# A change to a kernel

A Trainium2 kernel in raw Bass. Each change is traced through the code before it is run; then its result is given, and at the end why.

## The inputs

From the reference program:

~~~python
D_MODEL = 1024
BATCH = 1
SEQ = 512
DEPTH = 2
GRID_W = 64
CTX_LEN = 256
MLA_HEADS = 8
MLA_NOPE = 64
MLA_ROPE = 32
MLA_V = 64
MLA_QK = MLA_NOPE + MLA_ROPE
MLA_WIDTH = MLA_HEADS * MLA_V
Q_RANK = 256
KV_RANK = 128
SC_WIDTH = 256
SC_K = 3
CF_WIDTH = 256
CF_K = 31
D_MIX = MLA_WIDTH + SC_WIDTH + CF_WIDTH
IN_SPLITS = (Q_RANK, KV_RANK, MLA_ROPE, MLA_WIDTH, SC_WIDTH, SC_WIDTH, SC_WIDTH, SC_WIDTH, 2 * CF_WIDTH, CF_WIDTH)
D_IN = Q_RANK + KV_RANK + MLA_ROPE + MLA_WIDTH + 4 * SC_WIDTH + 3 * CF_WIDTH
ROPE_THETA = 10000.0
Q_BLOCK = 128
EPS = 1e-6
LN_EPS = 1e-5
DEPTH_2 = 1
HEAD_DIM = 64
N_HEADS_DIL = 8
N_HEADS_FOX = 8
D_DIL = N_HEADS_DIL * HEAD_DIM
D_FOX = N_HEADS_FOX * HEAD_DIM
D_MIX_2 = D_DIL + D_FOX
D_IN_2 = 3 * D_DIL + 3 * D_FOX + N_HEADS_FOX
DILATED_BRANCHES = ((128, 1), (512, 4), (2048, 16))
SEG = 128
BLOCK_Q = 128
N_BUCKETS = 32
MAX_DISTANCE = 2048
N_GROUPS = 4
EXPERTS_PER_GROUP = 8
N_EXPERTS = N_GROUPS * EXPERTS_PER_GROUP
D_EXPERT = 256
def setup_inputs(seed=0):
    out = dict(first_inputs(seed))
    for name, value in second_inputs(seed + 1).items():
        if name != "x":
            out[name + "_2"] = value
    return out
def setup_inputs(seed=0):
    import zlib
    import numpy as np
    out = dict(_drawn_inputs(seed))
    spreads = {}
    factors = {'q_norm_w': 8.0,
     'kv_norm_w': 5.466,
     'q_head_norm_w': 8.0,
     'k_head_norm_w': 8.0,
     'cf_conv_b': 3.1,
     'cf_ln_w': 4.962,
     'cf_ln_b': 4.354,
     'cf_pw_b': 3.43,
     'out_norm_dil_2': 4.054,
     'out_norm_fox_2': 3.52,
     'ffn_norm_2': 3.076,
     'b_router_group_2': 8.0,
     'b_router_expert_2': 8.0,
     'final_norm_2': 2.739}
    for name, (base, spread) in spreads.items():
        noise = np.random.default_rng([zlib.crc32(name.encode()), seed]).standard_normal(out[name].shape)
        drawn = base * np.exp(spread * noise) if base else spread * noise
        out[name] = __import__('jax').numpy.asarray(drawn.astype(out[name].dtype))
    for name, factor in factors.items():
        out[name] = (out[name] * factor).astype(out[name].dtype)
    return out
~~~

## The kernel

This version passes the check below. Parts that the changes do not touch are left out, as marked.

~~~python
from contextlib import ExitStack
import numpy as np
import concourse.bass as bass
from concourse import mybir
F32 = mybir.dt.float32
F32R = mybir.dt.float32r
I32 = mybir.dt.int32
U32 = mybir.dt.uint32
ACT = mybir.ActivationFunctionType
ALU = mybir.AluOpType
AX = mybir.AxisListType
NX = 512
# ... lines 13 to 15 left out
KT = 8
# ... lines 17 to 41 left out
N_W = W_2 + 24 + KT
# ... lines 43 to 75 left out
class Marks:
    def __init__(self, K, engine):
        self.counts, self.engine, self.n, self.apart, self.passed, self.newest = K.counts, engine, {}, {}, {}, None
# ... lines 79 to 82 left out
    def up(self, name, *key):
        base = name.split(".")[0]
        sem = f"{self.engine}_{FAMILY.get(base, base)}"
        count = self._count(sem, (name, *key), 1)
        if base not in ("hi", "lo"):
            self.newest = (sem, count)
        return self.counts.sem(sem), 1
# ... lines 90 to 131 left out
        place, before = self.places.pop(0)
# ... lines 133 to 137 left out
        place, before = self.hold(*event)
# ... lines 139 to 145 left out
    def add(self, steps, rate, wait=0):
# ... lines 147 to 186 left out
def small(K, name, l, n, i=0, cols=1):
    at = SMALL[name] + n * l + i
    return K.small[:, at:at + cols]
def setup(K, nc):
# ... lines 191 to 203 left out
    for l, a in ((0, 0), (1, 50)):
        nt = 6 if l == 0 else 4
# ... lines 206 to 240 left out
    K.place_of = plan(items, 16512, 229344)
# ... lines 242 to 246 left out
    K.sb = sb
    K.ident, K.ones, K.four = sb("ident", [128, 128]), sb("ones", [128, 128]), sb("four", [128, 32])
    K.ctab, K.stab = sb("ctab", [128, 4, 32]), sb("stab", [128, 4, 32])
    K.small, K.c2T, K.nhalf = sb("small", [128, SMALL["n"]]), sb("c2T", [128, KT, 32]), sb("nhalf", [128, 16])
    K.mod = sb("mod", [128, 2, 4, KT, 2])
    K.rope_w, K.rope_t = sb("rope_w", [128, 4, 32]), sb("rope_t", [128, 4, 4, 32])
    K.stat, K.modrow, K.small2 = sb("stat", [128, 256]), sb("modrow", [128, 512]), sb("small2", [128, SMALL2["n"]])
    K.xc = sb("xc", [128, KT, NT])
    K.wq = [sb(f"wmod0_{i}", [128, KT, 512], F32, *(("wgate2", 16384 * i - 16384) if i else ("wmod0", 0))) for i in range(3)]
    K.wg = [sb(f"wgate_{i}", [128, 2, 1024], F32, "wgate" if i < 2 else "wgate2", 8192 * (i % 2 if i < 2 else i - 2)) for i in range(6)]
    K.mod_jobs = [(l, part, c) for l, part in ((0, 2), (1, 0), (1, 1), (1, 2)) for c in range(4)]
    K.h = {(l, v): [sb(f"h{c}{p}{l}", [128, KT, n], F32R) for p in "hl"] for l in range(2) for v, (c, n) in enumerate((("x", NX), ("c", NC)))}
    K.h[2, 0] = [sb("hh2", [128, KT, NX], F32R), sb("hl2", [128, KT, NX], F32R)]
    K.acc = {(0, 0): sb("acc", [128, NX]), (0, 1): sb("accc", [128, NC])}
    for i in range(2):
        K.acc[1, i] = sb(f"acc_{i}", [128, 256], F32, "acc2", 1024 * i)
    K.x1, K.xc1 = sb("x1", [128, KT, NX]), sb("xc1", [128, KT, NC])
    K.xr = [sb(f"xr_{i}", [128, NX], F32, "xr", 4 * NX * i) for i in range(3)]
    K.tmp = {s: [sb(f"tmp{s}_{i}", [128, 816], F32, f"tmp{s}", 3264 * i) for i in range(5)] for s in "ace"}
    K.tmp["f"] = [sb(f"tmpf_{i}", [128, 512], F32, "tmpf", 2048 * i) for i in range(4)]
    K.raw = [sb(f"raw{i}", [128, 1024], F32, "raw", 4096 * i) for i in range(2)]
    weights(K)
    K.y = {}
# ... lines 270 to 278 left out
    K.psum = nc_psum
def weights(K):
    sb = K.sb
    ring = [[sb(f"w{p}{i}", [128, 1024], F32R, f"w{p}", 4096 * i) for i in range(2)] for p in ("hi", "lo")]
    K.hi, K.lo, K.w_free = [None] * N_W, [None] * N_W, [None] * N_W
# ... lines 284 to 297 left out
    before = [[[], []], [[], []]]
    for i in range(N_W):
        if i in own:
            where, n, skip, free = own[i]
            K.w_free[i] = [free, free]
            K.hi[i], K.lo[i] = (sb(f"{where}{n}{p}", [128, 1024], F32R, where, skip + 4096 * j) for j, p in enumerate("hl"))
# ... lines 304 to 306 left out
    K.lo_on_dve = (44, 45, 46, 51, 53, 55, 57) + tuple(range(58, 69)) + (83, 85, 87)
    d = K.d
    K.w_src = []
# ... lines 310 to 316 left out
def ahead(S, tiles, n=2 * N_W):
    for _ in range(n):
        if S.done < 2 * min(tiles, S.limit):
            S.split(S.done // 2, halves_of(S.done // 2)[S.done % 2])
            S.done += 1
def splits_act(S):
    K, e, q = S.K, S.e, S.q
# ... lines 324 to 329 left out
    K, e, q = S.K, S.e, S.q
# ... lines 331 to 338 left out
    K, e, q = S.K, S.e, S.q
# ... lines 340 to 350 left out
def sums_pe(S, s, before, src, event, nt, ready, first=True, done=True):
    K, e, q = S.K, S.e, S.q
    for i in range(nt):
        for w in q(*ready, ("ones",), *before):
            e.wait_ge(*w)
        m = e.matmul(s[:, i:i + 1], src[:, 128 * i:128 * i + 128], K.ones[:, 0:1], start=first and i == 0, stop=done, skip_group_check=True)
        if i == nt - 1:
            m.then_inc(*q.up(*event))
def mean_dve(S, s, ms, d, eps, ready, event):
    e, q = S.e, S.q
    for w in q(*ready):
        e.wait_ge(*w)
    e.tensor_scalar(ms, s, 1.0 / d, eps, ALU.mult, ALU.add).then_inc(*q.up(*event))
def root_pool(S, ms, rstd, n, ready, event):
    K, e, q = S.K, S.e, S.q
# ... lines 366 to 392 stand in the diff
    columns(0)
    mod0(3)
    ahead(S, 3)
    gates(0, 1)
    h(0)
    for c in range(4):
        if c == 3:
            ahead(S, 4)
# ... lines 401 to 412 left out
    K, e, q, d = S.K, S.e, S.q, S.K.d
# ... lines 414 to 427 left out
    head_walk(S, mod0=mod0, gates=gates)
def gate_load(S, j, ready):
    K, e, q = S.K, S.e, S.q
# ... lines 431 to 433 left out
    for w in q(*ready):
# ... lines 435 to 437 left out
def head_pe(S):
    K, e, q = S.K, S.e, S.q
    K.px = Ring(K.bank, [K.psum[:, 2048:3072], K.psum[:, 3072:4096]])
    K.ps_wide = [K.psum[:, 0:1024], K.psum[:, 1024:2048]]
    K.ps = Ring(K.bank, K.ps_wide)
    rows = {}
    def sums():
        s, before = K.px.take("mean", "x0")
        sums_pe(S, s, before, K.tmp["a"][0], ("ssq", "x0"), 6, [("sums", KT - 1)])
    def quarter(c):
        s, before = rows[c] = K.px.take("columns", c)
        for k in range(KT):
            for j in range(4):
                for w in q(("c2",), ("mod0", c), *before):
                    e.wait_ge(*w)
                m = e.matmul(s[32 * j:32 * j + 32, 0:128], K.c2T[:, k, :], K.wq[c % 3][:, k, 128 * j:128 * j + 128],
                             start=k == 0, stop=k == KT - 1, skip_group_check=True)
                if k == KT - 1 and j == 3:
# ... lines 456 to 462 stand in the diff
            e.wait_ge(*w)
        e.transpose(rows[c][0][:, 512:640], K.modrow[:, 0:128], K.ident[:, :]).then_inc(*q.up("turned0", c))
        if c == 0:
            K.head.append(K.px.hold("ev", 0, 2))
    def product(c, i):
        s, before = K.head[i]
        for k in (2 * c, 2 * c + 1):
            for part, x in (("hi", 0), ("lo", 0), ("hi", 1)):
                a = (K.hi if part == "hi" else K.lo)[i][:, 128 * k:128 * k + 128]
                for v, (o, n) in enumerate(segments(0)):
                    for w in q((part, i, k // 4), (("hh", "hl")[x], 0, v, k), *before):
# ... lines 474 to 480 left out
    head_walk(S, sums=sums, spread=spread, quarter=quarter, columns=columns, product=product)
def head_act(S):
    K, e, q = S.K, S.e, S.q
    tmp = K.tmp["a"]
    e.dma_start(K.ident[:, :], K.d["ident"]).then_inc(*q.land("ident"))
# ... lines 486 to 488 left out
    def sums():
        for k in range(KT):
            for w in q(("xc", k // 2), *([("sums", k - 4)] if k > 4 else [])):
# ... lines 492 to 498 left out
    def spread():
        for w in q(("spread", "x0", 5), ("sums", 6)):
# ... lines 501 to 508 left out
    head_walk(S, sums=sums, quarter=quarter, spread=spread, h=h)
def head_dve(S):
    K, e, q = S.K, S.e, S.q
    tmp, mod = K.tmp["a"], K.mod
    e.memset(K.ones[:, :], 1.0).then_inc(*q.up("ones"))
    e.memset(K.nhalf[:, :], -0.5).then_inc(*q.up("nhalf"))
    e.memset(K.c2T[:, :, :], 0.0).then_inc(*q.up("c2zero"))
    def sums():
        for k in range(1, KT):
            for w in q(("xsq", 0), ("xsq", k), *([("sums", k - 1)] if k > 1 else [])):
                e.wait_ge(*w)
# ... lines 520 to 526 stand in the diff
        k = slice(2 * c, 2 * c + 2)
        b = [small(K, "b_mod", 0, 24, 8 * part + 2 * c, 2).unsqueeze(2).to_broadcast([128, 2, 2]) for part in range(2)]
        nw = small(K, "norm_w", 0, 8, 2 * c, 2).unsqueeze(2).to_broadcast([128, 2, 2])
        for w in q(("turned0", c), ("small",)):
            e.wait_ge(*w)
        e.tensor_tensor(mod[:, 0, 1, k, :], view[:, 2:4, 0:2], b[1], ALU.add).then_inc(*q.up("scale0", c))
# ... lines 533 to 536 left out
    def h(c):
        for k in (2 * c, 2 * c + 1):
            t = tmp[(3, 4, 0)[k % 3]]
            for v, (o, n) in enumerate(segments(0)):
                for w in q(("scale", c), ("xc", k // 2), ("rb",), *([("hh", 0, v, k - 3), ("hl", 0, v, k - 3)] if k > 2 else [("sums", 7)])):
                    e.wait_ge(*w)
                e.scalar_tensor_tensor(t[:, o:o + n], K.xc[:, k, o:o + n], K.mod[:, 0, 1, k, v:v + 1], tmp[2][:, o:o + n], ALU.mult, ALU.mult).then_inc(*q.up("scaled", v, k))
        for k in (2 * c, 2 * c + 1):
            t = tmp[(3, 4, 0)[k % 3]]
            for v, (o, n) in enumerate(segments(0)):
# ... lines 547 to 549 left out
                e.scalar_tensor_tensor(lo[:, k, :], t[:, o:o + n], K.mod[:, 0, 0, k, v:v + 1], hi[:, k, :].bitcast(F32), ALU.add, ALU.subtract).then_inc(*q.up("hl", 0, v, k))
    head_walk(S, sums=sums, spread=spread, columns=columns, h=h)
def head_pool(S):
    K, e, q = S.K, S.e, S.q
    def sums():
        root_pool(S, K.stat[:, 0:6], K.stat[:, 8:14], 6, [("mean", "x0")], ("root", "x0"))
    head_walk(S, sums=sums)
# ... lines 557 to 562 left out
def layer_buffers(K, l):
    sb = lambda name, shape, dt=F32: K.sb(name + str(l), shape, dt)
    n_own, nt_q = layer_sizes(l)
    B = Ctx()
    B.wuq, B.wukv, B.pw, B.wkr = sb("wuq", [128, 2, 768]), sb("wukv", [128, 1024]), sb("pw", [128, 2, 256]), sb("wkr", [128, KT, 32])
    B.cqw, B.krT, B.krN = sb("cqw", [128, 3, NT]), sb("krT", [128, NT]), sb("krN", [128, 6, 32])
    B.glu, B.z = sb("glu", [128, 2, 828]), sb("z", [128, 2, 798])
    B.scp, B.scz = sb("scp", [128, 2, 772]), sb("scz", [128, 772])
    B.gate_a, B.gate_c = sb("ga", [128, 4, n_own]), sb("gc", [128, 2, n_own])
    B.qN, B.kN, B.vN = sb("qN", [128, nt_q, HEADS, QK]), sb("kN", [128, 6, HEADS, QK]), sb("vN", [128, 6, 512])
    B.tmp = K.tmp["a" if l == 0 else "c"]
    return B
def layer_walk(S, l, loads=nothing, mod=None, ctx_h=None, qkv=None, norm=None, conv=None, product=None, kr_product=nothing,
               kr_turn=nothing, sums=nothing, evict=nothing, pad=nothing, head=HEAD):
    w0, side = W_IN[l], S.side
    head = HEAD if l == 0 else 0
    S.limit = W_OUT[l] + 2
    if l and ctx_h:
        side.add(ctx_h, 1)
    ahead(S, w0 + head + 2)
# ... lines 583 to 586 left out
    def beside(at):
        for j in range(KT // 2):
            side.gap()
            if j % 2:
                ahead(S, w0 + at + 3, 1)
    for at, (name, i) in enumerate(TILES):
# ... lines 593 to 605 left out
        if at >= head:
            ahead(S, w0 + at + 2)
            (product or beside)(at)
            for which in later:
                sums(which)
# ... lines 611 to 625 left out
    K, e, q, d = S.K, S.e, S.q, S.K.d
    B = layer_buffers(K, l)
# ... lines 628 to 646 left out
    layer_walk(S, l, loads=loads, mod=mod(), head=HEAD)
def layer_pe(S, l):
    K, e, q = S.K, S.e, S.q
    B = layer_buffers(K, l)
    n_own, nt_q = layer_sizes(l)
    w0 = W_IN[l]
    everything = [(0, NX), (NX, NC)]
    def mod():
        for n, (_, _, c) in enumerate(K.mod_jobs):
# ... lines 656 to 667 left out
            if c == 3:
                for r in range(4):
                    for w in q(("modrow", n // 4)):
                        e.wait_ge(*w)
                    m = e.transpose(s[:, 512 + 128 * r:640 + 128 * r], K.modrow[:, 128 * r:128 * r + 128], K.ident[:, :])
# ... lines 673 to 677 left out
    def three(s, before, cols, m, part_of, ready, event, half_event=None):
        for k in range(KT):
            for part, x in ((0, 0), (0, 1), (1, 0)):
                a = part_of(part, k)
                for v, (o, n) in enumerate(cols):
                    for w in q(*ready(part, k // 4), (("hh", "hl")[x], l, v, k), *before):
# ... lines 684 to 694 left out
        s, before = K.ps.take("ev", l, at)
        three(s, before, everything if TILES[at][0] == "ckv" else segments(l), 128,
              lambda part, k: (K.hi, K.lo)[part][i][:, 128 * k:128 * k + 128], lambda part, h: [(("hi", "lo")[part], i, h)], ("prod", i), ("prod_half", i))
    def kr_product():
        s, before = K.ps.take("ev", l, KR)
        for kk in range(2):
            for x in range(2):
                for v, (o, n) in enumerate(everything):
                    for j in range(4):
                        k = 2 * j + kk
                        for w in q(("wkr", l), (("hh", "hl")[x], l, v, k), *before):
# ... lines 706 to 712 left out
    def sums(which):
        s, before = K.px.take("mean", l, which)
        f = 4 if which == "cq" else 2
        sums_pe(S, s, before, B.tmp[f], ("ssq", l, which), nt_q if which == "cq" else 6, [("csum", l) if which == "cq" else ("ev", l, AT["ckv", 0])])
    def kr_turn():
        s, before = K.px.take("krN", l)
# ... lines 719 to 727 left out
    def qkv():
        yield
        for i in range(6):
            n = 6 * l + i
            cols = slice(128 * i, 128 * i + 128)
            if i < nt_q:
# ... lines 734 to 750 left out
    def norm():
        zc = [(c, n, c if c == 0 else c + 30) for c, n in segments(l)]
        s, before = K.px.take("centred", l, 1)
        for j, (c, n, o) in enumerate(zc):
            for k in range(2):
                for w in q(("conv", l, 0, 30), ("conv", l, 1, 30), *before):
                    e.wait_ge(*w)
                m = e.matmul(s[:, c:c + n], K.ones[:, :], B.z[:, k, o:o + n], start=k == 0, stop=k == 1)
# ... lines 759 to 761 left out
        turn_pe(S, l, K.px, B, 0, 1, 0, 6)
        yield
        yield
        s, before = K.px.take("mean", l, "z")
        sums_pe(S, s, before, B.tmp[3], ("ssq", l, "z"), n_own // 128, [("zsq", l)])
        yield
        turn_pe(S, l, K.px, B, 0, 0, 0, nt_q)
# ... lines 769 to 775 stand in the diff
        for f in range(2):
            s, before = K.px.take("pw_out", l, f)
            for j, (c, n, o) in enumerate(zc):
                for k in range(2):
                    for w in q(("zs", l, 0), ("zs", l, 1), ("pw", l), *before):
                        e.wait_ge(*w)
                    m = e.matmul(s[:, c:c + n], B.pw[:, k, 128 * f:128 * f + 128], B.z[:, k, o:o + n], start=k == 0, stop=k == 1)
# ... lines 783 to 785 left out
    layer_walk(S, l, mod=mod(), ctx_h=S.ctx_h, qkv=qkv(), norm=norm(), product=product, kr_product=kr_product, kr_turn=kr_turn, sums=sums, evict=evict)
def layer_act(S, l):
    K, e, q = S.K, S.e, S.q
    B, tmp = layer_buffers(K, l), layer_buffers(K, l).tmp
    n_own, nt_q = layer_sizes(l)
    w0, stat = W_IN[l], K.stat
# ... lines 792 to 809 left out
    def evict(at, name, i):
# ... lines 811 to 821 left out
        elif name == "glu" and i >= 2:
# ... lines 823 to 825 left out
            e.activation(tmp[i - 2][:, 0:n_own], s[:, 0:n_own], ACT.Sigmoid).then_inc(*q.up("ev", l, at))
        elif name == "sc_in":
            for w in q(("u", l, 0) if i else ("ev", l, AT["glu", 0])):
                e.wait_ge(*w)
            e.activation(tmp[0][:, 0:n_own], s[:, 0:n_own], ACT.Copy).then_inc(*q.up("ev", l, at))
        elif name == "gb":
            for w in q(("ev", l, AT["sc_c", i])):
                e.wait_ge(*w)
            e.activation(tmp[0][:, 0:n_own], s[:, 0:n_own], ACT.Silu).then_inc(*q.up("ev", l, at))
            split_y_act(S, l, 4 + i, tmp[1], ("u", l, i), after(f"products{l}"))
        elif name in ("ga", "gc"):
            for w in q(*after(f"gates{l}")):
                e.wait_ge(*w)
            e.activation((B.gate_a if name == "ga" else B.gate_c)[:, i, :], s[:, 0:n_own], ACT.Silu).then_inc(*q.up("ev", l, at))
    def qkv():
# ... lines 841 to 845 left out
        for i in range(6):
            n = 6 * l + i
            if i < nt_q:
                q4 = K.bank["qc", n][:, :].rearrange("p (c n) -> p c n", c=2)[:, :, 0:384]
                for w in q(("qmm", n), ("root", l, "cq"), ("qss", n - 1) if i else ("ssq", l, "ckv")):
# ... lines 851 to 856 left out
            for w in q(("kvmm", n), ("root", l, "ckv"), ("kss", n - 1) if i else ("csum", l)):
# ... lines 858 to 865 left out
    def norm():
# ... lines 867 to 869 left out
        for k in range(2):
            for j, (c, n, o) in enumerate(zc):
                for w in q(("centred", l, k) if j == len(zc) - 1 else ("centring", l, k), ("qss", 6 * l + nt_q - 1), ("kss", 6 * l + 5)):
# ... lines 873 to 879 left out
        turned_act(S, l, A, 0, 0, 0, n_own, free)
# ... lines 881 to 894 left out
    layer_walk(S, l, mod=mod(), ctx_h=S.ctx_h, qkv=qkv(), norm=norm(), kr_product=kr_product, kr_turn=kr_turn, evict=evict)
def split_y_act(S, l, k, src, ready, free):
    K, e, q = S.K, S.e, S.q
# ... lines 898 to 902 left out
    K, e, q = S.K, S.e, S.q
# ... lines 904 to 908 left out
def layer_dve(S, l):
    K, e, q = S.K, S.e, S.q
    B, tmp = layer_buffers(K, l), layer_buffers(K, l).tmp
    n_own, nt_q = layer_sizes(l)
    w0, stat = W_IN[l], K.stat
    width, wide = (798, 770) if l == 0 else (512, 512)
    def mod():
        for n, (of, part, c) in enumerate(K.mod_jobs):
# ... lines 917 to 930 left out
            if part == 1:
                nw = small(K, "norm_w", of, 8, 0, 8).unsqueeze(2).to_broadcast([128, KT, 2])
# ... lines 933 to 947 left out
    def sums(which):
        nt, ms = (nt_q, stat[:, 16:16 + nt_q]) if which == "cq" else (6, stat[:, 24:30])
        mean_dve(S, K.bank["mean", l, which][:, 0:nt], ms, 256 if which == "cq" else 128, EPS, [("ssq", l, which), *begin_of(l)], ("mean", l, which))
# ... lines 951 to 983 left out
    def qkv():
        yield
        for i in range(6):
            n = 6 * l + i
            at = 64 + 64 * (i % 2)
            ss, rs, ff = stat[:, at:at + 16], stat[:, at + 16:at + 32], stat[:, at + 32:at + 48]
            yield
            earlier = [("kn", n - 2), ("k_rope", n - 2)] if n > 1 else []
            if i < nt_q:
# ... lines 993 to 1001 left out
            lo = 0 if i < nt_q else 8
# ... lines 1003 to 1009 left out
            for w in q(("qk_root", n), ("root", l, "ckv")):
                e.wait_ge(*w)
            e.tensor_scalar(ff[:, 8:16], rs[:, 8:16], stat[:, 8 + i:9 + i], None, ALU.mult).then_inc(*q.up("kf", n))
            if i < nt_q:
                for w in q(("root", l, "cq")):
                    e.wait_ge(*w)
                e.tensor_scalar(ff[:, 0:8], rs[:, 0:8], stat[:, i:i + 1], None, ALU.mult).then_inc(*q.up("qf", n))
            for w in q(("kf", n), ("kc", n)):
                e.wait_ge(*w)
            e.tensor_tensor(B.kN[:, i, :, 0:64], B.kN[:, i, :, 0:64], ff[:, 8:16].unsqueeze(2).to_broadcast([128, 8, 64]), ALU.mult).then_inc(*q.up("kn", n))
            if i < nt_q:
                for w in q(("qf", n), ("qc", n)):
                    e.wait_ge(*w)
                e.tensor_tensor(B.qN[:, i, :, :], B.qN[:, i, :, :], ff[:, 0:8].unsqueeze(2).to_broadcast([128, 8, QK]), ALU.mult).then_inc(*q.up("qn", n))
    def norm():
# ... lines 1025 to 1033 left out
                e.scalar_tensor_tensor(B.z[:, k, o:o + n], s[:, c:c + n], -1.0 / 256, B.z[:, k, o:o + n], ALU.mult, ALU.add).then_inc(
                    *q.up(*(("centred", l, k) if j == len(zc) - 1 else ("centring", l, k))))
        yield
        turned_dve(S, l, A, 0, 1, 0, NT, [])
        yield
        nt = n_own // 128
# ... lines 1040 to 1046 stand in the diff
        s = K.bank["normed", l, 1]
        for k in range(2):
            for j, (c, n, o) in enumerate(zc):
                for w in q(("spread", "z", l, nt - 1), ("z2", l, k, j)):
                    e.wait_ge(*w)
                e.tensor_tensor(B.z[:, k, o:o + n], B.z[:, k, o:o + n], s[:, c:c + n], ALU.mult).then_inc(
# ... lines 1053 to 1056 left out
        for f in range(2):
            for w in q(("pwmm", l, f), ("ev", l, AT["gc", f]), ("u", l, 1), ("yh", l, len(zc) - 1, 5), ("yl", l, len(zc) - 1, 5)):
                e.wait_ge(*w)
            e.scalar_tensor_tensor(tmp[f][:, 0:n_own], K.bank["pw_out", l, f][:, 0:n_own], small(K, "pw_b", l, 2, f), B.gate_c[:, f, :],
                                   ALU.add, ALU.mult).then_inc(*q.up("pw_out", l, f))
            yield
    layer_walk(S, l, mod=mod(), ctx_h=S.ctx_h, qkv=qkv(), norm=norm(), conv=conv, sums=sums, evict=evict)
def layer_pool(S, l):
    K, e, q = S.K, S.e, S.q
    B, tmp = layer_buffers(K, l), layer_buffers(K, l).tmp
    n_own, nt_q = layer_sizes(l)
    stat = K.stat
# ... lines 1069 to 1076 left out
    def evict(at, name, i):
        if (name, i) == ("cq", 1):
            nn = n_own
# ... lines 1080 to 1082 left out
        elif name == "gb":
            for w in q(("ev", l, at), ("ev", l, AT["sc_b", i])):
                e.wait_ge(*w)
            e.tensor_tensor(tmp[1][:, 0:n_own], tmp[1][:, 0:n_own], tmp[0][:, 0:n_own], ALU.mult).then_inc(*q.up("u", l, i))
            split_y_pool(S, l, 4 + i, tmp[1], ("u", l, i), after(f"products{l}"))
    def sums(which):
        nt, ms, rs = (nt_q, stat[:, 16:16 + nt_q], stat[:, 0:nt_q]) if which == "cq" else (6, stat[:, 24:30], stat[:, 8:14])
        root_pool(S, ms, rs, nt, [("mean", l, which)], ("root", l, which))
    def rope(x, cs, sn, o, ready, event):
        for a in range(2):
            for w in q(*ready, ("rope_t", l, 3)):
# ... lines 1094 to 1101 left out
    def weighed(x, r, ready, event):
        for w in q(*ready, ("rope_w", l)):
            e.wait_ge(*w)
        e.tensor_tensor(x, x, K.rope_w[:, r, :].unsqueeze(1).to_broadcast([128, x.shape[1], 32]), ALU.mult).then_inc(*q.up(*event))
# ... lines 1106 to 1109 left out
    def rope_queries(i, ready):
        x = B.qN[:, i, :, 64:96]
        if i >= 4:
            return weighed(x, 0, ready, ("q_rope", 6 * l + i))
        cs, sn = (K.rope_t[:, r, i, :].unsqueeze(1).to_broadcast([128, 8, 32]) for r in range(2))
        rope(x, cs, sn, tmp[4][:, 0:256].rearrange("p (h c) -> p h c", c=32), ready, ("q_rope", 6 * l + i))
    def qkv():
        for i, tab in ((0, K.ctab), (1, K.stab), (2, K.ctab), (3, K.stab)):
            for w in q(("rope_w", l), ("ctab",), ("stab",)):
                e.wait_ge(*w)
            e.tensor_tensor(K.rope_t[:, i, :, :], tab[:, :, :], K.rope_w[:, i, :].unsqueeze(1).to_broadcast([128, 4, 32]), ALU.mult).then_inc(*q.up("rope_t", l, i))
        yield
        for i in range(6):
            n = 6 * l + i
            at = 64 + 64 * (i % 2)
            ss, rs = stat[:, at:at + 16], stat[:, at + 16:at + 32]
            yield
            lo = 0 if i < nt_q else 8
            for w in q(("qk_mean", n), ("nhalf",), *([("kn", n - 2), ("k_rope", n - 2)] if n > 1 else [])):
                e.wait_ge(*w)
            e.tensor_tensor(rs[:, lo:16], ss[:, lo:16], K.nhalf[:, lo:16], ALU.pow).then_inc(*q.up("qk_root", n))
# ... lines 1131 to 1138 left out
            e.tensor_tensor(B.kN[:, i, :, 64:96], B.krN[:, i:i + 1, :].to_broadcast([128, 8, 32]),
                            rs[:, 8:16].unsqueeze(2).to_broadcast([128, 8, 32]), ALU.mult).then_inc(*q.up("k_rope", n))
            if i < nt_q:
                rope_queries(i, [("qn", n), *([("q_rope", n - 1)] if i else [])])
        K.counts.at["roped", l] = K.counts.at["k_rope", 6 * l + 5] if l else K.counts.at["q_rope", 5]
    def norm():
# ... lines 1145 to 1147 left out
        e.tensor_tensor(tmp[3][:, 0:n_own], tmp[3][:, 0:n_own], tmp[2][:, 0:n_own], ALU.add).then_inc(*q.up("zsq", l))
        yield
        yield
        nt = n_own // 128
        root_pool(S, stat[:, 40:40 + nt], stat[:, 48:48 + nt], nt, [("mean", l, "z")], ("root", l, "z"))
# ... lines 1153 to 1157 left out
    layer_walk(S, l, loads=loads, ctx_h=S.ctx_h, qkv=qkv(), norm=norm(), evict=evict, sums=sums, pad=pad)
# ... lines 1159 to 1165 left out
def attention_walk(S, l, turn=nothing, rest=nothing, scores=nothing, normalise=nothing, turn_p=nothing, values=nothing):
# ... lines 1167 to 1208 left out
def attention_buffers(K, l):
    per, units, due = attention_order(l)
    n_own, _ = layer_sizes(l)
# ... lines 1212 to 1214 left out
    A.qT, A.kT = ([[K.sb(f"{name}{l}_{b}{p}", [128, n], F32R) for p in "hl"] for b in range(2)] for name, n in (("qT", n_own), ("kT", NT)))
# ... lines 1216 to 1218 left out
    A.S = K.bank.get(("places of scores", l))
# ... lines 1220 to 1236 left out
    K, e, q = S.K, S.e, S.q
    s, before = places.take("turned_lo", l, h, which, t0)
# ... lines 1239 to 1246 left out
    K, e, q = S.K, S.e, S.q
# ... lines 1248 to 1253 left out
    K, e, q = S.K, S.e, S.q
# ... lines 1255 to 1261 left out
    K, e, q = S.K, S.e, S.q
# ... lines 1263 to 1267 left out
def attention_pe(S, l):
    K, e, q = S.K, S.e, S.q
    K.bank["places of scores", l] = [place for place, _ in K.ps.places]
    s_free = [before for _, before in K.ps.places]
    A, B = attention_buffers(K, l), layer_buffers(K, l)
    units, per = A.units, A.per
    K.G = Ring(K.bank, [])
    K.G.places = [(place[:, 512 * i:512 * i + 512], before) for place, before in K.px.places for i in range(2)]
# ... lines 1276 to 1278 left out
    def scores(u):
# ... lines 1280 to 1284 left out
        for n, (t, outs) in enumerate(jobs):
            for p, (qpart, kpart) in enumerate(((0, 0), (0, 1), (1, 0))):
                a = A.qT[b][qpart][0:QK, 128 * t:128 * t + 128]
                for j, (o, c, w_) in enumerate(outs):
                    ready = [(("turned_hi", "turned_lo")[qpart], l, h, 0, i // 4 * 4 if h else 0), (("turned_hi", "turned_lo")[kpart], l, h, 1, 4 if h and c >= NX else 0)]
# ... lines 1290 to 1305 left out
        s, before = K.G.take("gated", l, u)
# ... lines 1307 to 1317 left out
    attention_walk(S, l, turn=turn, scores=scores, turn_p=turn_p, values=values)
    done = {i: before for place, before in K.G.places for i in range(4) if place is g_places[i]}
    K.px.places = [(place, (*done[2 * j], *done[2 * j + 1])) for j, (place, _) in enumerate(K.px.places)]
    K.ps.places = [(A.S[u % 2], (("weights", l, u),)) for u in (len(units) - 2, len(units) - 1)]
def attention_act(S, l):
    K, e, q = S.K, S.e, S.q
# ... lines 1324 to 1350 left out
    attention_walk(S, l, turn=turn, scores=scores, turn_p=turn_p, values=values)
# ... lines 1352 to 1417 left out
def attention_sp(S, l):
    K, e, q = S.K, S.e, S.q
    if l == 0:
        for w in q(("zeros",)):
            e.wait_ge(*w)
        e.dma_start(K.ybuf.rearrange("(p c) n -> p c n", c=8), K.sb("zero", [128, D])[:, :].unsqueeze(1).to_broadcast([128, 8, D])).then_inc(*q.land("zero"))
# ... lines 1424 to 1430 left out
def out_walk(S, l, product=nothing, step=nothing, h_steps=None, middle=nothing):
    S.limit = W_OUT[l] + KT
    for s in range(2):
        for f in range(KT):
# ... lines 1435 to 1440 left out
            if s and f < 2:
                S.limit += 1
                ahead(S, S.limit)
# ... lines 1444 to 1535 left out
class NextH:
    def __init__(self, K, l, s):
        v, c, n = out_passes(l)[s]
        self.nt, self.n, self.c = n // 128, n, 0 if l == 0 else c
        self.key = (l + 1, s)
        self.h = K.h[1, s] if l == 0 else K.h[2, 0]
        self.x = (lambda k: (K.x1, K.xc1)[s][:, k, :]) if l == 0 else (lambda k: K.x1[:, k, c:c + n])
# ... lines 1543 to 1549 stand in the diff
    K = S.K
    H = NextH(K, l, s)
    place, before = K.px.take("mean", "h", *H.key)
# ... lines 1553 to 1559 stand in the diff
def next_h_act(S, l, s):
    K, e, q = S.K, S.e, S.q
    H = NextH(K, l, s)
    yield
    yield
    for k in range(KT):
        hi = H.h[0][:, k, H.c:H.c + H.n]
        for w in q(("scaled_h", *H.key, k), *H.free):
            e.wait_ge(*w)
        if l == 0:
            e.activation(hi, H.tmp[k][:, 0:H.n], ACT.Identity, bias=K.mod[:, 1, 0, k, s:s + 1]).then_inc(*q.up("hh", *H.key, k))
        else:
            e.activation(hi, H.tmp[k][:, 0:H.n], ACT.Copy).then_inc(*q.up("hh", *H.key, k))
        yield
def next_h_dve(S, l, s):
    K, e, q = S.K, S.e, S.q
# ... lines 1576 to 1582 stand in the diff
        weight = K.mod[:, 1, 1, k, s:s + 1] if l == 0 else K.small2[:, k:k + 1]
        for w in q(("spread", "h", *H.key, H.nt - 1), *([("mod_columns", 1), ("mod_scale", 1)] if l == 0 else [("small2",)]), ("x", l, s, k),
                   *([("hh", *H.key, k - 3), ("hl", *H.key, k - 3)] if k > 2 else [("hl", *H.key[:1], s - 1, KT - 1)] if s else [])):
            e.wait_ge(*w)
        e.scalar_tensor_tensor(H.tmp[k][:, 0:H.n], H.x(k), weight, place[:, 0:H.n], ALU.mult, ALU.mult).then_inc(*q.up("scaled_h", *H.key, k))
        if l == 0 and k:
            next_h_lo(S, H, k - 1)
        if l == 0 and k == KT - 1:
            next_h_lo(S, H, k)
        yield
def next_h_lo(S, H, k):
    K, e, q = S.K, S.e, S.q
    hi, lo = (p[:, k, H.c:H.c + H.n] for p in H.h)
    for w in q(("hh", *H.key, k), *H.free):
        e.wait_ge(*w)
    e.scalar_tensor_tensor(lo, H.tmp[k][:, 0:H.n], K.mod[:, 1, 0, k, H.s:H.s + 1], hi.bitcast(F32), ALU.add, ALU.subtract).then_inc(*q.up("hl", *H.key, k))
def next_h_pool(S, l, s):
    K, e, q = S.K, S.e, S.q
    H = NextH(K, l, s)
    root_pool(S, H.ms, H.rs, H.nt, [("mean", "h", *H.key)], ("root", "h", *H.key))
    yield
    yield
    for k in range(KT):
        for j in ([k - 1] if k else []) + ([k] if k == KT - 1 else []):
            if l:
                hi, lo = (p[:, j, H.c:H.c + H.n] for p in H.h)
                for w in q(("scaled_h", *H.key, j), ("hh", *H.key, j), *H.free):
                    e.wait_ge(*w)
                e.tensor_tensor(lo, H.tmp[j][:, 0:H.n], hi.bitcast(F32), ALU.subtract).then_inc(*q.up("hl", *H.key, j))
# ... lines 1612 to 1614 left out
def second_buffers(K):
# ... lines 1616 to 1625 left out
    C.y = [[sb(f"y2{p}{g}", [128, 4, NX], F32R) for p in "hl"] for g in "df"]
# ... lines 1627 to 1629 left out
def v_walk(S, product=nothing, copy=nothing, h_steps=None, turn=nothing):
    S.limit = W_2 + 8
    for i in range(2):
        for kk in range(8):
            ahead(S, W_2 + kk + 3)
# ... lines 1635 to 1649 left out
def v_pe(S):
    K, e, q = S.K, S.e, S.q
    places = {}
    def product(i, kk, t):
# ... lines 1654 to 1658 left out
        for j in range(2):
            k = 2 * k2 + j
            for x, part in ((0, 0), (1, 0), (0, 1)):
                for w in q((("hi", "lo")[part], W_2 + kk, j), (("hh", "hl")[x], 2, i, k), *before):
# ... lines 1663 to 1670 left out
    def turn(t):
        s, before = (K.ps, K.px)[t // 2].take("xN", t)
        for k in range(KT):
            for w in q(("x", 1, t // 2, KT - 1), *before):
                e.wait_ge(*w)
            m = e.transpose(s[:, 128 * k:128 * k + 128], K.x1[:, k, 128 * t:128 * t + 128], K.ident[:, :])
# ... lines 1677 to 1813 left out
def second_pe(S):
# ... lines 1815 to 1848 left out
    def scores(g):
# ... lines 1850 to 1856 left out
        for j in range(n):
            for odd, (s, before) in enumerate(places):
                r = slice(64 * odd, 64 * odd + 64)
                if j < 3:
                    a, b, ready = terms[j]
                    a, b = a[r, c], b[r, 0:w_]
                else:
                    a, b, ready = C.sel[r, 2 * (p - 4) + odd, :], C.fC[r, 0:w_], [("sel",), ("fC", 2 * odd), ("fC", 2 * odd + 1)]
# ... lines 1865 to 1987 left out
def second_dve(S):
# ... lines 1989 to 2034 left out
    def scores(g):
        p, i = divmod(g, T2)
        n = 128 * (i + 1)
        for odd, u in enumerate((2 * g, 2 * g + 1)):
            P, h, c0 = C.P[u % 6], 2 * p + odd, 192 + 8 * (u % 8)
            tab, ready = (C.tri, ("tri",)) if p >= 4 else (C.tab[h % 4], ("tab", h))
# ... lines 2041 to 2286 left out
def last_act(S):
# ... lines 2288 to 2300 left out
    def rows(t):
        for w in q(("row_root", t)):
            e.wait_ge(*w)
        e.activation(R.h2[t % 3][:, :], C.xN[:, t, :], ACT.Copy, scale=R.rs[:, t:t + 1]).then_inc(*q.up("row", t))
# ... lines 2305 to 2323 left out
def last_dve(S):
# ... lines 2325 to 2328 left out
    def weights():
        for w in q(("wr",), ("small2",), *after("last")):
            e.wait_ge(*w)
        e.tensor_tensor(R.wr[:, :, :], R.wr[:, :, :], K.small2[:, 17:25].unsqueeze(2).to_broadcast([128, KT, 36]), ALU.mult).then_inc(*q.up("wr2"))
# ... lines 2333 to 2350 left out
    def logits(t, c):
        if c:
            for w in q(("logitsmm", t), ("row_root", t), ("rc",)):
                e.wait_ge(*w)
            e.scalar_tensor_tensor(R.L[:, t, :], K.bank["logits", t][:, 0:36], R.rs[:, t:t + 1], const("bias", 36), ALU.mult, ALU.add).then_inc(*q.up("logits", t))
    def choose(t):
# ... lines 2357 to 2382 left out
        e.tensor_tensor_reduce(groups, groups, key4.unsqueeze(2).to_broadcast([128, 4, 8]), 1.0, -3.0e38, ALU.add, ALU.max, v1).then_inc(*done("v1"))
# ... lines 2384 to 2432 left out
    def place(last):
# ... lines 2434 to 2451 left out
        e.tensor_tensor_scan(R.inc[:, 1:NE + 1], K.ones[:, 0:NE], R.nb, 0.0, ALU.mult, ALU.add).then_inc(*done("inc"))
        e.tensor_tensor(R.H, at3, along(const("past128", NE), T2), ALU.is_gt).then_inc(*done("H1"))
# ... lines 2454 to 2457 left out
        e.tensor_tensor(R.H, R.H, along(R.past, T2), ALU.mult).then_inc(*done("H2"))
# ... lines 2459 to 2461 left out
        e.tensor_tensor(flat(R.G), flat(R.G), flat(R.H), ALU.add).then_inc(*done("G3"))
# ... lines 2463 to 2506 left out
def last_pool(S):
    K, e, q = S.K, S.e, S.q
    R = last_buffers(K)
    def squares(t):
        for w in q(("row_mean", t), *after("last")):
            e.wait_ge(*w)
        e.tensor_tensor(R.rs[:, t:t + 1], R.ms[:, t:t + 1], K.nhalf[:, 0:1], ALU.pow).then_inc(*q.up("row_root", t))
# ... lines 2514 to 2778 left out
def experts_sp(S):
# ... lines 2780 to 2788 left out
    def rezero():
        for w in q(("tail.zeros",), *[("yin", t) for t in range(T2)]):
            e.wait_ge(*w)
        e.dma_start(K.ybuf.rearrange("(p c) n -> p c n", c=8), E.yin[0][:, 0, :].unsqueeze(1).to_broadcast([128, 8, D])).then_inc(*q.land("rezeroed"))
# ... lines 2793 to 2828 left out
    def up(job, xt, j, free):
        s, before = take(*ev("he", job))
        x, ws = E.XT, weights_of(K, E, job)
        n = 128 // len(ws)
        for k in range(KT):
            for i, (gu, loaded, _, _) in enumerate(ws):
                o = slice(n * i, n * i + n)
                for w in q(ev("XT", job, 0), ev("XT", job, 1), loaded, *before):
                    e.wait_ge(*w)
                m = e.matmul(s[o, :], x[:, k, o], gu[:, k, :], start=k == 0, stop=k == KT - 1, skip_group_check=True)
                if k == KT - 1 and i == len(ws) - 1:
                    m.then_inc(*q.up(*ev("up", job)))
# ... lines 2841 to 2898 left out
    def up(job, xt, j, free):
        for w in q(ev("up", job), *free):
            e.wait_ge(*w)
        e.activation(E.he[j][:, :], K.bank[ev("he", job)][:, 0:256], ACT.Silu).then_inc(*q.up(*ev("silu", job)))
# ... lines 2903 to 2920 left out
def experts_dve(S):
# ... lines 2922 to 2924 left out
    def turn_x(job, buf, xt, free):
# ... lines 2926 to 2929 left out
        e.tensor_tensor(x[:, 0:4, :], s, K.small2[:, 17:21].unsqueeze(2).to_broadcast([128, 4, 128]), ALU.mult).then_inc(*q.up(*ev("XT", job, 0)))
    def up(job, xt, j, free):
        for w in q(ev("silu", job)):
            e.wait_ge(*w)
        e.tensor_tensor(E.he[j][:, :], K.bank[ev("he", job)][:, 256:512], E.he[j][:, :], ALU.mult).then_inc(*q.up(*ev("he", job)))
# ... lines 2935 to 2982 left out
def experts_pool(S):
# ... lines 2984 to 3015 left out
    def squares(n, ready):
# ... lines 3017 to 3023 left out
        e.tensor_tensor(E.rs2[:, t:t + 1], m, K.nhalf[:, 0:1], ALU.pow).then_inc(*q.up("tail.root", n))
# ... lines 3025 to 3244 left out
~~~

## The check

Each version is built for the chip and then run in the instruction-level simulator with its race detector on. The run must end, and the outputs must be finite and agree with the reference within bounds. A version can fail by a data race, a semaphore race, a deadlock, NaN or inf, wrong values, a read of memory that it has not written, or a refusal by the build. The simulator fills memory that was never written with NaN and refuses most reads of bytes that still belong to an earlier tile. The race detector takes semaphore waits and drains, with what follows from them, as order. Queue order serves between TensorE's matmuls and transposes, except in the row-tile case below; on another engine it does not order a compute instruction's write after an earlier compute instruction's read, whatever the distance. It also counts as data races, when nothing orders them, two engines on one PSUM bank and 32-partition quadrant, reads included; two matmuls from different row tiles of one tiling mode into one bank and quadrant; and two Pool instructions in which different Q7 cores both read or both write the same 16 partitions, the cores being counted from each operand's start partition. A wait on an engine's compute instruction covers its earlier compute instructions. Most reads of SBUF or PSUM bytes last written under another tensor's name are refused, padding included.

## Change 1, to the kernel above

~~~diff
--- before.py
+++ after.py
@@ -366,27 +366,23 @@
     for w in q(*ready, ("nhalf",)):
         e.wait_ge(*w)
     e.tensor_tensor(rstd, ms, K.nhalf[:, 0:n], ALU.pow).then_inc(*q.up(*event))
-def spread_dve(S, rstd, nt, diag, ready, key):
+def spread_pe(S, s, before, nt, rstd, key, ready):
     K, e, q = S.K, S.e, S.q
     for i in range(nt):
-        for w in q(*ready, ("ident",)):
-            e.wait_ge(*w)
-        e.tensor_scalar(diag[:, 128 * i:128 * i + 128], K.ident[:, :], rstd[:, i:i + 1], None, ALU.mult).then_inc(*q.up("diag", *key, i))
-def spread_pe(S, s, before, nt, diag, key):
-    K, e, q = S.K, S.e, S.q
-    for i in range(nt):
-        for w in q(("diag", *key, i), ("ones",), *before):
-            e.wait_ge(*w)
-        e.matmul(s[:, 128 * i:128 * i + 128], K.ones[:, :], diag[:, 128 * i:128 * i + 128], start=True, stop=True).then_inc(*q.up("spread", *key, i))
+        for w in q(*ready, ("ident",), *before):
+            e.wait_ge(*w)
+        m = e.matmul(s[:, 128 * i:128 * i + 128], rstd[:, i:i + 1].to_broadcast([128, 128]), K.ident[:, :], start=True, stop=True)
+        if i == nt - 1:
+            m.then_inc(*q.up("spread", *key, i))
 HEAD = 3
 def segments(l):
     return [(0, NX), (NX, NC)] if l == 0 else [(0, NX)]
 def head_walk(S, sums=nothing, spread=nothing, quarter=nothing, columns=nothing, h=nothing, product=nothing, mod0=nothing, gates=nothing):
     S.limit = 4
     sums()
-    ahead(S, 1)
     mod0(1)
     mod0(2)
+    ahead(S, 1)
     ahead(S, 2)
     quarter(0)
     spread()
@@ -456,7 +452,7 @@
                     m.then_inc(*q.up("quarter", c))
     def spread():
         s, before = K.px.take("rb")
-        spread_pe(S, s, before, 6, K.tmp["a"][1], ("x0",))
+        spread_pe(S, s, before, 6, K.stat[:, 8:14], ("x0",), [("root", "x0")])
         K.head = [K.ps.take("ev", 0, 0), K.ps.take("ev", 0, 1)]
     def columns(c):
         for w in q(("modrow0", c), ("ident",)):
@@ -520,7 +516,6 @@
             e.tensor_tensor(tmp[0][:, 0:NT], tmp[0][:, 0:NT], tmp[(k - 1) % 4 + 1][:, 0:NT], ALU.add).then_inc(*q.up("sums", k))
         mean_dve(S, K.bank["mean", "x0"][:, 0:6], K.stat[:, 0:6], D, EPS, [("ssq", "x0")], ("mean", "x0"))
     def spread():
-        spread_dve(S, K.stat[:, 8:14], 6, tmp[1], [("root", "x0"), ("sums", 5)], ("x0",))
         e.tensor_reduce(K.four[:, :], K.ident[:, :].rearrange("p (j c) -> p c j", c=32), AX.X, ALU.add).then_inc(*q.up("four"))
     def columns(c):
         view = K.bank["columns", c][:, 512:640].rearrange("p (j r) -> p j r", j=4)
@@ -769,7 +764,7 @@
         for _ in range(1 + l):
             yield
         s, before = K.px.take("normed", l, 1)
-        spread_pe(S, s, before, n_own // 128, B.tmp[4], ("z", l))
+        spread_pe(S, s, before, n_own // 128, K.stat[:, 48:54], ("z", l), [("root", l, "z")])
         yield
         yield
         yield
@@ -1040,7 +1035,6 @@
         mean_dve(S, K.bank["mean", l, "z"][:, 0:nt], stat[:, 40:40 + nt], 256, LN_EPS, [("ssq", l, "z"), *begin_of(l)], ("mean", l, "z"))
         yield
         yield
-        spread_dve(S, stat[:, 48:54], nt, tmp[4], [("root", l, "z"), ("k_rope", 6 * l + 5), ("q_rope", 6 * l + nt_q - 1)], ("z", l))
         turned_dve(S, l, A, 0, 0, 0, n_own, [])
         for _ in range(1 + l):
             yield
@@ -1543,7 +1537,7 @@
         at = 32 * s if l == 0 else 40 * s
         self.ms, self.rs = K.stat[:, at:at + self.nt], K.stat[:, at + 8:at + 8 + self.nt]
         tmp = K.tmp["ce"[l]]
-        self.diag, self.tmp = tmp[2], [tmp[(3, 4, 2)[k % 3]] for k in range(KT)]
+        self.tmp = [tmp[(3, 4, 2)[k % 3]] for k in range(KT)]
         self.free = after(f"half{l}") if s == 0 or l else after("out0")
         self.l, self.s = l, s
 def next_h_pe(S, l, s):
@@ -1553,7 +1547,7 @@
     sums_pe(S, place, before, K.acc[l, s], ("ssq", "h", *H.key), H.nt, [("acc", l, s, KT - 1)])
     yield
     place, before = K.px.take("scaled_h", *H.key, KT - 1)
-    spread_pe(S, place, before, H.nt, H.diag, ("h", *H.key))
+    spread_pe(S, place, before, H.nt, H.rs, ("h", *H.key), [("root", "h", *H.key)])
     yield
     for _ in range(KT):
         yield
@@ -1576,7 +1570,6 @@
     H = NextH(K, l, s)
     mean_dve(S, K.bank["mean", "h", *H.key][:, 0:H.nt], H.ms, D, EPS, [("ssq", "h", *H.key), *H.free], ("mean", "h", *H.key))
     yield
-    spread_dve(S, H.rs, H.nt, H.diag, [("root", "h", *H.key)] + ([("hl", *H.key[:1], s - 1, KT - 1)] if s else []), ("h", *H.key))
     yield
     place = K.bank["scaled_h", *H.key, KT - 1]
     for k in range(KT):
~~~

### Trace

1. Hunks, in the diff's order:
   - `spread_dve` goes. `spread_pe` now multiplies stationary `rstd[:, i:i + 1].to_broadcast([128, 128])` by moving `K.ident`, and increments only at `i == nt - 1`.
   - `head_walk`: `ahead(S, 1)` moves behind `mod0(1)` and `mod0(2)`.
   - `head_pe.spread`: reads `K.stat[:, 8:14]`, ready `("root", "x0")`.
   - `head_dve.spread`: the `spread_dve` call goes; the `tensor_reduce` into `K.four` stays.
   - `layer_pe.norm`: reads `K.stat[:, 48:54]`, ready `("root", l, "z")`.
   - `layer_dve.norm`: the `spread_dve` call on `tmp[4]` goes.
   - `NextH`: `diag` goes. `next_h_pe` reads `H.rs`. `next_h_dve` loses its `spread_dve` call.

2. Arithmetic of the new matmul. The Trainium skill's TensorE page gives `lhsT.T @ rhs`. With lhsT[k, m] = rstd[k] and rhs = identity, out[m, n] = rstd[n] on every row m. The old form, ones times diag(rstd), gives the same. Both operands are F32 in SBUF with 128 partitions. The stationary operand has a free step of 0 and its partition step is one row of `stat`. The output is 128 columns, so trip 0 covers columns 0 to 127, trip 3 covers 384 to 511, and trips 4 and 5 fall in the next bank. No trip crosses a bank. Each has `start=True`, which clears bits and leaves earlier columns' data. Values hold.

3. Does a consumer wait for a `spread` event that no longer exists? The printed ones are `("spread", "x0", 5)`, `("spread", "z", l, nt - 1)` and `("spread", "h", *H.key, H.nt - 1)`. With nt = 6, the only increment carries i = 5. For layer 1, n_own = 512, nt = 4 and i = 3. For H with n = 256, nt = 2 and i = 1. All match. TensorE matmuls complete in program order, so the last covers the others.

4. Who writes the new PE operand? `root_pool` writes `K.stat[:, 8:14]` and signals `("root", "x0")`. For z it writes `stat[:, 48:48 + nt]` and signals `("root", l, "z")`; trip i reads column 48+i with i < nt, inside what was written. `H.rs` is written under `("root", "h", *H.key)`. The keys agree.

5. Is `stat` rewritten while PE still reads it? The next Pool write to 8:14 is the layer 0 `ckv` root. It waits for `("mean", 0, "ckv")`, a DVE instruction that waits for `("ssq", 0, "ckv")`, a PE matmul issued after the spread. That wait covers the earlier PE reads. The z and H roots and means pass through a later PE `ssq` in the same way, for instance DVE's write of 40:44 in layer 1 after PE's read of `H.rs` at 40:42. Closed.

6. The moved `ahead(S, 1)`. On engines whose `mod0` is `nothing`, the sequence is unchanged. On the loading queue, tile 2 is loaded after `wq` 1 and 2. Those occupy slots 1 and 2 of three, and slot reuse starts only with `mod0(3)`, after `quarter(0)`. The body of `mod0` is left out; no printed line makes a cycle. PE's spread waits for root, which follows from mean and then from PE's own earlier ssq, so there is no cycle there either.

7. Waits removed with `spread_dve` in `next_h_dve`: root, ident, and for s = 1 `("hl", *H.key[:1], s - 1, KT - 1)`. The `scaled_h` loop for k <= 2 and s = 1 still lists that same `hl`, which itself follows `hh`. For k > 2 it waits for the k-3 events. Root is now covered by the PE spread. `tmp[2]` has no PE reader left in `next_h_pe`. Closed.

8. Waits removed in `layer_dve.norm`: root z, `k_rope`, `q_rope`. They guarded `tmp[4]`, which the Pool rope uses and which DVE no longer writes there. The z product waits for `("spread", "z", l, nt - 1)`. The following `turned_dve` consumes PE output. Later users of `tmp[4]` are in left-out lines; no printed line breaks.

9. Waits removed in `head_dve.spread`: `("root", "x0")`, `("sums", 5)` and `("ident",)`. The first two guarded the diagonal. What stays is `e.tensor_reduce(K.four[:, :], K.ident[:, :].rearrange(...), AX.X, ALU.add)`, which has no wait before it. It reads `K.ident`. Who writes that? ACT issues `e.dma_start(K.ident[:, :], K.d["ident"]).then_inc(*q.land("ident"))`, a DMA. Here only a wait on its landing can order the reduce after it.

10. Does an earlier DVE wait supply that order? DVE's sequence is three memsets; then `sums()` with waits for `("xsq", 0)`, `("xsq", k)` and `("sums", k - 1)`; then `mean_dve` with `("ssq", "x0")`; then `ahead(S, 1)` and `ahead(S, 2)`, whose splits concern raw weights; then `spread()`. `mod0`, `quarter` and `gates` are `nothing` on DVE.
    - `xsq` comes from ACT, which waits for `("xc", k // 2)`, not for ident. ACT issuing the DMA is not its landing: the DMA page says the semaphore's full 16 shows the data landed.
    - `ssq` comes from PE, whose `sums_pe` waits for `sums` and `ones` only. PE's first printed ident wait is in `spread_pe`, after `ssq`, and DVE does not wait for that before the reduce.
    - The xc loads are separate DMAs. They are on SP's queue and ident is on ACT's, so their landing says nothing about ident.
    
    In the old code, trip 0 of `spread_dve` waited for `("ident",)` directly in front of the reduce. That was the order, and it is gone.

11. How would it show? The ident DMA is issued at the start of `head_act`, while the reduce follows eight squares, seven adds, the PE sums and the mean. The bytes have very likely landed by then, so NaN is unlikely and values would be right. The race detector takes semaphore waits and drains, with what follows from them, as order and finds DMA write against DVE read of `ident` unordered.

12. Weighing. The matmul form, event keys and `stat` reuse hold. The fault certain on every schedule is the unordered read of `K.ident` by DVE's `four` reduce. A race report is forecast, ahead of an unwritten read, which would need a very late DMA. The remaining doubt is an ident wait hidden in the left-out split code.

Verdict before the run: it fails with a data race (chance of passing: 7 in 100).

### Result

The version failed with a data race.

~~~text
RaceCondition: Single-core race (core 0)
READ(ident_49) without proper synchronization with prior op WRITE(ident_49) that updates s_ident to 16, but this READ only waited on s_ident >= 0. The prior op is SDMA packets on HWDGE queue of Activation (qActDynamicHW) engines 0,1,2,3,4,5,6,7,8,9,10,11,12,13,14,15 (#0 on engine 0).
Prior Instruction I-9237 : ACT DMACopy out=[dt.float32@ident_49_set:[[128, 128], [1, 128]]] in=[dt.float32@in_ident_dram_set:[[128, 128], [1, 128]]] queue=qActDynamicHW mode=Copy oob_is_err=True cce_op=AluOpType.bypass single_packet=False ant_dge_precooked=True  update:S[s_ident]+=16
Current Instruction I-11688 : DVE TensorReduce out=[dt.float32@four_51_set:[[32, 128], [1, 32]]] in=[dt.float32@ident_49_set:[[128, 128], [1, 32], [32, 4]]] op=AluOpType.add axis=AxisListType.X  update:S[s_dve_head]++1
~~~

## Trying a fix

Steps 9 and 10 found this. The message's prior write is ACT's DMA I-9237 into `ident_49`, which brings `s_ident` to 16; the current read is DVE's `TensorReduce` I-11688 into `four_51`, which waited only for 0. The reduce needs its own `("ident",)` wait.

~~~diff
--- before.py
+++ after.py
@@ -517,4 +517,6 @@
         mean_dve(S, K.bank["mean", "x0"][:, 0:6], K.stat[:, 0:6], D, EPS, [("ssq", "x0")], ("mean", "x0"))
     def spread():
+        for w in q(("ident",)):
+            e.wait_ge(*w)
         e.tensor_reduce(K.four[:, :], K.ident[:, :].rearrange("p (j c) -> p c j", c=32), AX.X, ALU.add).then_inc(*q.up("four"))
     def columns(c):
~~~

DVE now waits for the full landing of `ident` before the reduce, as it did through `spread_dve`. ACT issues that DMA at the head's start without needing anything from DVE, so no cycle arises. No buffer or count changes. The remaining risk is a later fault that the early race hid: a left-out line that leaned on the removed root, `k_rope` or `q_rope` waits. The printed reuses of `stat` and the temporaries are ordered, so a pass is likely. Chance of passing: 87 in 100.

The patched version passed the check.

The run confirms that the missing wait was the reported fault and that the left-out lines hide no second fault the check finds; the patched version was not run on a chip. The added wait cures the fault and gives up no part of the change. A wait at the start of `sums` in `head_dve` would also serve, but would hold the adds too. The moved `ahead(S, 1)` was not tested alone.

## Why change 1 failed

By the Trainium skill's DMA page, only the semaphore's full 16 shows that data has landed. Before the change, the `("ident",)` wait inside `spread_dve` gave DVE that order; the one in `spread_pe` holds PE, and DVE does not wait for a later PE instruction before the reduce.

On a chip the same order is missing, so `four` could be summed from bytes not yet landed. The DMA is issued far earlier, so a wrong result would be rare; not run.

The trace in hindsight. The forecast was right and by the real cause. Steps 9 and 10 decided it: the first found the reduce left without a wait, the second ruled out `xsq`, `ssq` and the `xc` loads as substitutes. The result settles the doubt left in step 12, an `ident` wait hidden in the split code.

Step 8 is false in two details. Its list of removed waits leaves out `("ident",)`, which `spread_dve` also had, and root z did not guard `tmp[4]`: it ordered the read of `stat[:, 48:54]` after Pool's write, an order that PE's own root wait now gives. Neither changes the forecast.

Steps 6 and 8 rested partly on left-out lines, the body of `mod0` and later users of `tmp[4]`. Step 10 took the split code, also left out, to concern raw weights only. The patched version keeps the new `spread_pe` and the moved `ahead(S, 1)`, and its pass agrees with the conclusions of steps 2 to 8, in the simulator only.

To carry over. When a helper call is removed from an engine's stream, list every wait inside it. For each later instruction that relied on one of them, on that engine or on another that waits for it, check that some other wait still gives the order, both for data it reads, here a DMA-loaded constant, and for bytes it overwrites.
